# A change to a kernel

A Trainium2 kernel in raw Bass. Each change is traced through the code before it is run; then its result is given, and at the end why.

## The inputs

From the reference program:

~~~python
D_MODEL = 1024
BATCH = 1
SEQ = 512
DEPTH = 2
N_MIXERS = 2
N_CONV_LAYERS = (DEPTH + 1) // 2
N_SGU_LAYERS = DEPTH // 2
CONV_WIDTH = 3
SGU_WIDTH = 2 * D_MODEL
SGU_HEADS = 8
SGU_HEAD_DIM = SGU_WIDTH // SGU_HEADS
CHUNK = 128
N_EXPERTS = 16
N_GROUPS = 4
EXPERTS_PER_GROUP = N_EXPERTS // N_GROUPS
TOP_K = 2
EXPERT_FF = D_MODEL // 2
DEEPNORM_ALPHA = (2 * DEPTH) ** 0.25
DEEPNORM_BETA = (8 * DEPTH) ** -0.25
LN_EPS = 1e-5
kernel_name = 'hybrid_conv_sgu_grouped_moe_deepnorm'
_drawn_inputs = setup_inputs
def setup_inputs(seed: int = 0) -> dict:
    key = jax.random.key(seed)
    ks = jax.random.split(key, 20)
    f32 = jnp.float32
    D, E, F = D_MODEL, N_EXPERTS, EXPERT_FF
    nrm = lambda k, shape, scale: jax.random.normal(k, shape, f32) * scale
    return {
        'x': nrm(ks[0], (BATCH, SEQ, D), 1.0),
        'a_w_in': nrm(ks[1], (N_CONV_LAYERS, D, 3 * D), D ** -0.5),
        'a_conv_w': nrm(ks[2], (N_CONV_LAYERS, CONV_WIDTH, D), CONV_WIDTH ** -0.5),
        'a_w_out': nrm(ks[3], (N_CONV_LAYERS, D, D), D ** -0.5 * DEEPNORM_BETA),
        'b_w_in': nrm(ks[4], (N_SGU_LAYERS, D, 2 * SGU_WIDTH), D ** -0.5),
        'b_ln_g': 1.0 + nrm(ks[5], (N_SGU_LAYERS, SGU_WIDTH), 0.02),
        'b_ln_b': nrm(ks[6], (N_SGU_LAYERS, SGU_WIDTH), 0.02),
        'b_ws': nrm(ks[7], (N_SGU_LAYERS, SGU_HEADS, CHUNK, CHUNK), CHUNK ** -0.5),
        'b_bs': 1.0 + nrm(ks[8], (N_SGU_LAYERS, SGU_HEADS, CHUNK), 0.1),
        'b_w_out': nrm(ks[9], (N_SGU_LAYERS, SGU_WIDTH, D), SGU_WIDTH ** -0.5 * DEEPNORM_BETA),
        'router_w': nrm(ks[10], (D, E), D ** -0.5),
        'router_bias': nrm(ks[11], (E,), 0.01),
        'moe_w_gate': nrm(ks[12], (DEPTH, E, D, F), D ** -0.5),
        'moe_w_up': nrm(ks[13], (DEPTH, E, D, F), D ** -0.5),
        'moe_w_down': nrm(ks[14], (DEPTH, E, F, D), F ** -0.5 * DEEPNORM_BETA),
        'ln_mix_g': 1.0 + nrm(ks[15], (DEPTH, D), 0.02),
        'ln_mix_b': nrm(ks[16], (DEPTH, D), 0.02),
        'ln_ffn_g': 1.0 + nrm(ks[17], (DEPTH, D), 0.02),
        'ln_ffn_b': nrm(ks[18], (DEPTH, D), 0.02),
    }
def setup_inputs(seed=0):
    import zlib
    import numpy as np
    out = dict(_drawn_inputs(seed))
    spreads = {}
    factors = {'b_ln_g': 3.956, 'b_ln_b': 5.588}
    for name, (base, spread) in spreads.items():
        noise = np.random.default_rng([zlib.crc32(name.encode()), seed]).standard_normal(out[name].shape)
        drawn = base * np.exp(spread * noise) if base else spread * noise
        out[name] = __import__('jax').numpy.asarray(drawn.astype(out[name].dtype))
    for name, factor in factors.items():
        out[name] = (out[name] * factor).astype(out[name].dtype)
    return out
~~~

## The kernel

This version passes the check below. Parts that the changes do not touch are left out, as marked.

~~~python
import concourse.bass as bass
from concourse import mybir
from contextlib import ExitStack
F32 = mybir.dt.float32
F32R = mybir.dt.float32r
BF16 = mybir.dt.bfloat16
I32 = mybir.dt.int32
ALU = mybir.AluOpType
ACT = mybir.ActivationFunctionType
AX = mybir.AxisListType
P = 128
D = 1024
S = 512
NT = S // P
KD = D // P
BANK = 512
E = 16
T = 112
# ... lines 19 to 21 left out
KF = F // P
# ... lines 23 to 27 left out
KB = 1024
UN = 1024
RING = 8
# ... lines 31 to 75 left out
class Chain:
    def __init__(self, eng, sem):
        self.eng, self.sem, self.n, self.i, self.per = eng, sem, 0, 0, 0
    def post(self, ins):
        ins.then_inc(self.sem, 1)
        self.n += 1
    def sync(self):
        self.eng.wait_ge(self.sem, self.n if isinstance(self.i, int) else self.i * self.per + self.n)
    def step(self, ins):
        self.post(ins)
# ... lines 86 to 95 left out
def hybrid_decoder(nc, x, x_t, w_dense0, w_moe, w_dense1, conv_w, router_w, router_bias,
                   w_s, b_s, v_gain, v_bias, ln_par, out):
    ctx = ExitStack()
    with ctx:
# ... lines 100 to 113 left out
        hi = place("hi", [P, RING, UN], F32R)
        lo = place("lo", [P, RING, UN], F32R)
# ... lines 116 to 140 left out
        xgT_hi = place("xgT_hi", [P, KD, P], F32R, 16 * KB)
        xgT_lo = place("xgT_lo", [P, KD, P], F32R, 20 * KB)
        sgate = place("sgate", [P, F], F32, 24 * KB)
        hid = place("hid", [P, F], F32, 26 * KB)
        hT_hi = place("hT_hi", [P, KF, P], F32R, 28 * KB)
        hT_lo = place("hT_lo", [P, KF, P], F32R, 30 * KB)
        y_last = [[[place(f"y_last{l}_{q}_{part}", [P, D], F32R, o * KB) for part, o in zip(("hi", "lo"), offs)]
# ... lines 148 to 150 left out
        hT_last = [place(f"hT_last_{part}", [P, KF, P], F32R, o) for part, o in (("hi", 16 * KB), ("lo", 20 * KB))]
# ... lines 152 to 237 left out
        ps = ctx.enter_context(nc.psum_tensor("ps", [P, 8, BANK], F32))
# ... lines 239 to 348 left out
        def split_hi(act, n, step=0, i=0):
# ... lines 350 to 356 left out
            nc.scalar.activation(hi[:, s, :], flat(raw_units(n)), ACT.Copy).then_inc(hi_ready, 1)
        def wait_raw(eng, n):
            eng.wait_ge(raw_in[raw_slot(n) // 2], PAIRS[n] * 16)
        def split_lo(eng, n, step=0, i=0):
            s = slot_of(n)
            eng.wait_ge(hi_ready, at(LO, n, step, i))
            eng.tensor_tensor(lo[:, s, :], flat(raw_units(n)), hi[:, s, :], ALU.subtract).then_inc(lo_ready, 1)
        def passes(out_, a_hi, a_lo, b_hi, b_lo, first, last):
            nc.tensor.matmul(out_, a_hi, b_hi, start=first, stop=False)
            nc.tensor.matmul(out_, a_hi, b_lo, start=False, stop=False)
            return nc.tensor.matmul(out_, a_lo, b_hi, start=False, stop=last)
# ... lines 368 to 390 left out
        def rows_by_slot(chain, layer, es=slice(0, E)):
# ... lines 392 to 439 left out
        def overflow_pool(pool, layer, spare):
            o, load = over[layer], heavy(pool, layer)
            chain = Chain(pool, o.pool)
            def expert(turn, e):
                q = e + E * (turn - 1)
                src = idx[0:T, e:e + 1] if isinstance(e, int) else idx[0:T, bass.ds(e, 1)]
                chain.post(nc.gpsimd.tensor_copy(idx_col[0:T, 0:1], src))
# ... lines 447 to 560 left out
        def overflow_pe(pe, layer, load, soon, sum_by_slot, sum_half):
            o = over[layer]
            def expert(turn, e):
# ... lines 564 to 570 left out
                for k in range(EP):
# ... lines 572 to 581 left out
                    for u in range(2):
                        r = 2 * k + u
                        for h in range(2):
                            cols = slice(u * UN + h * BANK, u * UN + (h + 1) * BANK)
                            if r < GU:
                                ins = nc.tensor.matmul(ps[0:T, h, :], x_over[:, r, 0:T], w_over[layer][:, k % 2, cols],
                                                       start=(r == 0), stop=(r == GU - 1))
                            else:
                                ins = nc.tensor.matmul(ps[0:T, 2 + h, :], h_over[:, r - GU, 0:T], w_over[layer][:, k % 2, cols],
# ... lines 591 to 650 left out
                    step = 0 if isinstance(i, int) else 2 * EU
                    for k in range(GU // 2):
                        load_pair(gu0(layer, e + 1) + 2 * k, expert_pair(e + 1, i, k), step, i)
                    for k in range(DN // 2):
                        load_pair(dn0(layer, e) + 2 * k, expert_pair(e, i, GU // 2 + k), step, i)
                for k in range(GU // 2):
                    load_pair(gu0(layer, 0) + 2 * k, w_moe[layer, 0, k, :, :])
                turn(0)
                turn(1)
                with sp.Fori(0, 6) as i:
                    turn(2, i)
                    turn(3, i)
                turn(14)
                for k in range(DN // 2):
                    load_pair(dn0(layer, E - 1) + 2 * k, w_moe[layer, E - 1, GU // 2 + k, :, :])
            def sums(layer):
                def load(k, t):
                    sp.dma_start(Y[layer][k][t][:, :], y_rows[layer][k * S + t * P:k * S + (t + 1) * P, :]) \
                      .then_inc(tile1_in[k] if t else (first_in, second_in)[k][0], 16)
                wait_rows_out(sp, layer)
                for t in range(2 - layer):
                    if t == 1:
                        wait_lo(sp, dn0(layer, E - 1) + DN - 1)
                    for k in range(2):
                        load(k, t)
            experts(0)
            load_pair(V0, w_dense1[NC // 2, :, :])
            sums(0)
            for k in range(1, 8):
                load_pair(V0 + 2 * k, w_dense1[NC // 2 + k, :, :])
            for k in range(NC // 2):
                load_pair(U0 + 2 * k, w_dense1[k, :, :])
            for k in range(8):
                load_pair(SO0 + 2 * k, w_dense1[NC + k, :, :])
            experts(1)
            sums(1)
        @block.gpsimd
        def _(pool):
            chain = Chain(pool, pool_step)
            spare = pool.alloc_register("spare")
            for t_, v_ in ((eps, EPS), (ones_b, 1.0), (ones_f, 1.0), (warm, 1.0)):
                chain.post(nc.gpsimd.memset(t_[:, :], v_))
            chain.step(nc.gpsimd.memset(ch[:, 0:2], 0.0))
            chain.post(nc.gpsimd.affine_select(out=ident[:, :], in_=ones_f[:, :], compare_op=ALU.is_equal, fill=0.0,
                                               base=0, pattern=[[-1, P]], channel_multiplier=1))
            chain.post(nc.gpsimd.affine_select(out=tri[:, :], in_=ones_b[:, :], compare_op=ALU.is_ge, fill=0.0,
                                               base=0, pattern=[[1, P]], channel_multiplier=-1))
            chain.post(nc.gpsimd.affine_select(out=earlier[:, :, :],
                                               in_=ones_f[:, 0:G * G].rearrange("p (i j) -> p i j", i=G),
                                               compare_op=ALU.is_gt, fill=0.0,
                                               base=0, pattern=[[1, G], [-1, G]], channel_multiplier=0))
            chain.step(nc.gpsimd.iota(iota_i[:, :], pattern=[[1, P]], base=1, channel_multiplier=0))
            chain.step(nc.gpsimd.tensor_copy(iota_s[:, :], iota_i[:, :]))
            chain.step(nc.gpsimd.iota(iota_i[:, 0:NT], pattern=[[P, NT]], base=0, channel_multiplier=0))
            chain.step(nc.gpsimd.tensor_copy(tok_par[:, :, :, 0], iota_i[:, 0:NT, None].to_broadcast([P, NT, E])))
            chain.step(nc.gpsimd.iota(iota_i[:, 0:NT], pattern=[[0, NT]], base=0, channel_multiplier=1))
            chain.post(nc.gpsimd.tensor_copy(tok_par[:, :, :, 1], iota_i[:, 0:NT, None].to_broadcast([P, NT, E])))
            chain.step(nc.gpsimd.memset(tok_par[:, :, :, 2], 1.0))
            chain.step(nc.gpsimd.iota(iota_i[:, 0:E], pattern=[[1, E]], base=0, channel_multiplier=0))
            chain.step(nc.gpsimd.tensor_copy(e_num[:, :], iota_i[:, 0:E]))
            chain.step(nc.gpsimd.iota(iota_i[:, 0:1], pattern=[[0, 1]], base=S, channel_multiplier=1))
            chain.post(nc.gpsimd.tensor_copy(no_row[:, 0:1], iota_i[:, 0:1]))
            chain.step(nc.gpsimd.iota(iota_i[:, 1:2], pattern=[[0, 1]], base=-S, channel_multiplier=-1))
            nc.gpsimd.tensor_copy(no_row[:, 1:2], iota_i[:, 1:2]).then_inc(consts, 1)
            nc.gpsimd.memset(X[:, 0, :], 0.0).then_inc(consts, 1)
            pool.wait_ge(ws_in, 16)
            nc.gpsimd.affine_select(out=bsb[:, :, :], in_=ws_sum[:, :, :], compare_op=ALU.is_ge, fill=0.0,
                                    base=0, pattern=[[0, H], [-1, P]], channel_multiplier=1).then_inc(ws_masked, 1)
            def fetch(layer, c, i=0):
                e, b, n = plus(c, i), c % 2, plus(c + E * layer, i)
                if c + E * layer >= 2:
                    pool.wait_ge(xgT_ready, n - 1)
                    if gathers(layer, c) > 1:
                        pool.wait_ge(xg_in[b], 16 * (gathers(layer, c) - 1))
                gather(pool, b, idx[0:T, e:e + 1]).then_inc(xg_in[b], 16)
            def add_out(layer, c, i=0):
                e, b, n = plus(c, i), c % 2, plus(c + STORED * layer, i)
                pool.wait_ge(y_copied, n + 1)
                pool.wait_ge(slot_gate_ready, layer + 1)
                scatter(pool, layer, y[0:T, b, :], odx[0:T, e:e + 1]).then_inc(y_out[b], 16)
# ... lines 731 to 736 stand in the diff
                    fetch(layer, e)
                pool.wait_ge(idx_ready, 2 * layer + 2)
                def turn(e, i=0):
                    if e + 3 < E:
                        fetch(layer, e + 3, i)
                    if e:
                        add_out(layer, e - 1, i)
                pool.wait_ge(zero_out, 16 * 4)
                for e in range(STORED + 1):
                    turn(e)
                wait_rows_out(pool, layer)
                for t in range(2 - layer, NT):
                    pool.dma_start(X[:, t, :], y_rows[layer][t * P:(t + 1) * P, :], accum_op=ALU.add) \
                        .then_inc(first_in[t], 16)
                for t in range(2 - layer, NT):
                    pool.wait_ge(first_in[t], 16 if t == 1 else 16 * (layer + 1))
                    pool.dma_start(X[:, t, :], y_rows[layer][S + t * P:S + (t + 1) * P, :], accum_op=ALU.add) \
                        .then_inc(second_in[t], 16)
                    if layer == 0 and t == 2:
                        wait_lo(pool, V0 + 1)
                        pool.wait_ge(tile1_in[0], 16)
                        chain.step(nc.gpsimd.tensor_tensor(X[:, 1, :], X[:, 1, :], Y[0][0][1][:, :], ALU.add))
                        pool.wait_ge(tile1_in[1], 16)
                        nc.gpsimd.tensor_tensor(X[:, 1, :], X[:, 1, :], Y[0][1][1][:, :], ALU.add).then_inc(tile1_added, 1)
            experts(0)
            overflow_pool(pool, 0, spare)
            wait_rows_out(pool, 0)
            pool.wait_ge(sum_taken, 1)
            pool.dma_start(bsb[:, :, :].rearrange("p h i -> p (h i)"), b_s.partition_broadcast(P)).then_inc(bs_in, 16)
            pool.wait_ge(g_ready, 14)
            pool.dma_start(rgb[1][:, :], ln_par[1, 0, :, :].rearrange("g (k p) -> (g k) p", p=P)).then_inc(rgb_in[1], 16)
            experts(1)
            overflow_pool(pool, 1, spare)
            for t in range(NT - 1):
                pool.wait_ge(scaled, t + 1)
                pool.wait_ge(par_in, 32 * 4)
                nc.gpsimd.tensor_tensor(X[:, t, :], X[:, t, :], ffn_par[1][:, 1, :], ALU.add).then_inc(normed_p, 1)
        @block.scalar
        def _(act):
            preloads = Chain(act, act_step)
            def copy(o, i_):
                return nc.scalar.activation(o, i_, ACT.Copy)
            def preload(func):
                preloads.step(nc.scalar.activation(warm[:, :], eps[:, :], func))
            for c in range(4):
                act.wait_ge(xt_in[c], 16)
                copy(xT_hi[:, 2 * c:2 * c + 2, :], xT_raw[:, 2 * c:2 * c + 2, :]).then_inc(xt_hi, 1)
                if c == 0:
                    split_hi(act, 0)
            for n in (1, 2):
                split_hi(act, n)
            for o, i_ in ((rw[:, :, :], router_w), (rbias[:, :], router_bias.partition_broadcast(P)),
                          (cw[:, :, :], conv_w), (vg[:, :], v_gain), (vb[:, :], v_bias)):
                act.dma_start(o, i_).then_inc(small_in, 16)
            act.dma_start(rgb[0][:, :], ln_par[0, 0, :, :].rearrange("g (k p) -> (g k) p", p=P)).then_inc(rgb_in[0], 16)
            for n in range(3, CRING):
                split_hi(act, n)
            act.dma_start(ws_sum[:, :, :], w_s).then_inc(ws_in, 16)
            act.wait_ge(consts, 2)
            for l in (0, 1):
                for k in range(2):
                    act.dma_start(y_rows[l][k * S:(k + 1) * S, :].rearrange("(t p) d -> p t d", p=P),
                                  X[:, 0:1, :].to_broadcast([P, NT, D])).then_inc(zero_out, 16)
            def spatial_weights(dst):
                copy(dst[:, :, :].rearrange("p h i -> p (h i)"),
                     ps[:, 6:8, :].rearrange("p b n -> p (b n)")).then_inc(ws_copied, 1)
            def conv_tile(c, i, ahead):
                j = plus(c, i)
                for n in ahead[:-1]:
                    split_hi(act, n, CRING, i)
                act.wait_ge(unit_used, plus(3 * c + 3, i, 6))
                if c:
                    act.wait_ge(bz_ready, j)
                copy(cgate[:, :], ps[:, 3 * (c % 2) + 1, :]).then_inc(c_ready, 1)
                split_hi(act, ahead[-1], CRING, i)
                act.wait_ge(bz_ready, j + 1)
                copy(tile_of(bz_hi, j), z[:, :]).then_inc(bz_hi_ready, 1)
            conv_tile(0, 0, (6, 7, 8))
            act.wait_ge(ws_tr, 1)
            spatial_weights(wcT)
# ... lines 817 to 850 left out
            def experts(layer):
                m0 = E * layer
                def x_hi(c, i=0):
                    act.wait_ge(xgT_ready, plus(c + m0 + 1, i))
                    copy(xgT_hi[:, :, 0:T], slots(ps[:, 5:7, :])).then_inc(xgT_hi_ready, 1)
# ... lines 856 to 863 left out
                def h_hi(c, i=0, dst=hT_hi):
# ... lines 865 to 891 left out
                def last_turns():
# ... lines 893 to 897 left out
                    h_hi(E - 1, dst=hT_last[0])
# ... lines 899 to 1030 left out
        def _(dve):
# ... lines 1032 to 1071 left out
            def router_weights(layer):
# ... lines 1073 to 1076 left out
                chain.post(nc.vector.tensor_copy(scr[layer]["c2"][:, :], r_sum[layer][:, 1, :]))
# ... lines 1078 to 1088 left out
            def half_moments(t, h):
                chain.post(nc.vector.bn_stats(stats[:, h, :], X[:, t, h * BANK:(h + 1) * BANK]))
            def moments(q, t):
                for h in range(2):
                    chain.post(nc.vector.bn_stats(stats[:, h, :], X[:, t, h * BANK:(h + 1) * BANK]))
# ... lines 1094 to 1098 left out
            def norm(q, t, par, n_par, last_step=True, src=None, parts=1):
# ... lines 1100 to 1110 left out
                for c in range(parts):
                    cols = slice(c * n, (c + 1) * n)
                    nc.vector.scalar_tensor_tensor(out=X[:, t, cols], in0=X[:, t, cols], scalar=rstd[:, t:t + 1],
                                                   in1=par[:, 1, cols], op0=ALU.mult, op1=ALU.add).then_inc(normed, 1)
            def mixed(layer, t):
                def take(cols, src, n):
                    nc.vector.scalar_tensor_tensor(out=X[:, t, cols], in0=X[:, t, cols], scalar=ALPHA, in1=src,
# ... lines 1118 to 1142 left out
            def route(layer, t):
# ... lines 1144 to 1152 left out
                chain.post(nc.vector.tensor_tensor(scr[layer]["beats"][:, :, :, 0, :], other, mine, ALU.is_gt))
# ... lines 1154 to 1163 left out
                chain.post(nc.vector.tensor_tensor(scr[layer]["gbeats"][:, :, 0, :], other, mine, ALU.is_gt))
# ... lines 1165 to 1230 left out
            def experts(layer):
                m0 = E * layer
                def x_lo(c, i=0):
                    dve.wait_ge(xgT_hi_ready, plus(c + m0 + 1, i))
                    nc.vector.tensor_tensor(xgT_lo[:, :, 0:T], slots(ps[:, 5:7, :]), xgT_hi[:, :, 0:T], ALU.subtract) \
# ... lines 1236 to 1243 left out
                def h_lo(c, i=0, parts=(hT_hi, hT_lo)):
# ... lines 1245 to 1260 left out
                def last_turns():
# ... lines 1262 to 1266 left out
                    h_lo(E - 1, parts=hT_last)
                    def y_lo(q, cols, src):
                        dve.wait_ge(yl_hi_ready, 3 * layer + q)
                        last = min(q - 1, 1)
                        nc.vector.scalar_tensor_tensor(out=y_last[layer][last][1][0:T, cols], in0=src,
                                                       scalar=slot_gate[0:T, E - 2 + last:E - 1 + last],
                                                       in1=y_last[layer][last][0][0:T, cols], op0=ALU.mult,
# ... lines 1274 to 1304 left out
            def combine(layer):
# ... lines 1306 to 1314 left out
                def first_tile():
                    for h in range(2):
                        cols = slice(h * BANK, (h + 1) * BANK)
                        dve.wait_ge(sum_ready, SUMS[0] * layer + h + 1)
                        ins = nc.vector.tensor_tensor(X[:, 0, cols], X[:, 0, cols], ps[:, SB[layer][0] + h, :], ALU.add)
# ... lines 1320 to 1324 left out
                        chain.post(nc.vector.bn_stats(stats[:, h, :], X[:, 0, cols]))
# ... lines 1326 to 1334 left out
                def moments_of_sum(t):
                    for h in range(2):
                        dve.wait_ge(sum_ready, SUMS[0] + 2 * t + h + 1)
                        chain.post(nc.vector.bn_stats(stats[:, h, :], ps[:, SB[1][t] + h, :]))
# ... lines 1339 to 1368 left out
            def v_part(half, t, b):
                nb = 2 * half + b
                dve.wait_ge(v_copied, 2 * NT * half + 2 * t + b + 1)
                chain.post(nc.vector.bn_stats(v_parts[:, t, nb, :], V[:, 4 * nb:4 * nb + 4, t, :]))
# ... lines 1373 to 1380 left out
            for t in range(NT):
                ins = nc.vector.bn_aggr(mv[:, t, :], v_parts[:, t, :, :].rearrange("p a b -> p (a b)"))
                if t < NT - 1:
                    chain.post(ins)
# ... lines 1385 to 1441 left out
        def _(pe):
            def conv_tile(c, i=0):
# ... lines 1444 to 1446 left out
                for g in range(3):
# ... lines 1448 to 1450 left out
                    for k in range(KD):
# ... lines 1452 to 1454 left out
                        ins = passes(ps[:, 3 * (c % 2) + g, :], hi[:, s, w], lo[:, s, w], xT_hi[:, k, :], xT_lo[:, k, :],
# ... lines 1456 to 1489 left out
            def mix(layer, t, between):
# ... lines 1491 to 1497 left out
                for m, (k, h, n) in enumerate(steps):
                    s = slot_of(n)
                    if layer == 0:
# ... lines 1501 to 1508 left out
                        cols, bank = slice(h * BANK, (h + 1) * BANK), (6, 0)[t % 2] + h
                        last_of_unit = h == 1
                        first, last = k == 0, k == KD - 1
                    else:
# ... lines 1513 to 1515 left out
                        cols, bank = slice((k % 2) * BANK, (k % 2 + 1) * BANK), 4 + t
                        last_of_unit = k % 2 == 1
                        first, last = k == 0, k == NC - 1
                    ins = passes(ps[:, bank, :], a_hi, a_lo, hi[:, s, cols], lo[:, s, cols], first, last)
# ... lines 1520 to 1550 left out
                dst = ps[:, LGB[layer], 160:160 + E]
                for u in range(t):
                    nc.tensor.matmul(dst, ones_b[:, :], sel[:, u, :], start=(u == 0), stop=False)
                nc.tensor.matmul(dst, tri[:, :], sel[:, t, :], start=(t == 0), stop=True).then_inc(pos_ready, 1)
            def first_rows(layer, t):
                pe.wait_ge(normed, NORMS * layer + t + 1)
                pe.wait_ge(hot0_ready, NT * layer + t + 1)
                for k in range(KD):
                    ins = nc.tensor.matmul(ps[:, 5 + k // 4, (k % 4) * P:(k % 4) * P + T], X[:, t, k * P:(k + 1) * P],
                                           scr[layer]["hot0"][:, t, :], start=(t == 0 and k % 4 == 0), stop=(t == NT - 1),
                                           skip_group_check=True)
                if t == NT - 1:
                    ins.then_inc(xgT_ready, 1)
            def first_ids(layer, t):
                pe.wait_ge(hot_ready, 2 * NT * layer + t + 1)
                ins = sum_by_slot(hot[layer][t], IDA[layer], t, 0, 3, range(NA))
                if t == NT - 1:
                    ins.then_inc(ids_ready, 1)
            def counts(layer):
                for u in range(NT):
                    ins = nc.tensor.matmul(ps[:, LGB[layer], 192:192 + E], ones_b[:, :], sel[:, u, :],
                                           start=(u == 0), stop=(u == NT - 1))
                ins.then_inc(cnt_ready, 1)
            def sum_by_slot(onehot, bank, t, first, n, es=range(E)):
                for e in es:
                    ins = nc.tensor.matmul(ps[:, bank, n * e:n * (e + 1)], onehot[:, e, :],
                                           tok_par[:, t, e, first:first + n],
                                           start=(t == 0 and e == es[0]), stop=(t == NT - 1), skip_group_check=True)
                return ins
            def gates_to_slots(layer, t):
                if t == 0:
                    pe.wait_ge(gates_done, layer + 1)
                pe.wait_ge(hot_ready, 2 * NT * layer + NT + t + 1)
                ins = sum_by_slot(hot[layer][t], 7, t, 0, 7)
                if t == NT - 1:
                    ins.then_inc(gates_by_slot, 1)
            def mix_and_route(layer):
                def T_(t):
                    def f():
                        if layer == 0 and t == NT - 1:
                            turn_tile(t, TRB[layer], first_wait=lambda h: pe.wait_ge(mix_taken, NT + h))
                            return
                        pe.wait_ge(mix_taken, (NT + 1) * layer + t + 1)
                        turn_tile(t, TRB[layer])
                    return f
                L = lambda t: lambda: logits(layer, t)
                C = lambda t: lambda: positions(layer, t)
                mix(layer, 0, {})
                mix(layer, 1, {0: (T_(0),), 1: (L(0),)})
                mix(layer, 2, {0: (C(0), T_(1)), 1: (L(1),)})
                mix(layer, 3, {0: (C(1), T_(2)), 1: (L(2),)})
                positions(layer, 2)
                T_(3)()
                first_rows(layer, 0)
                logits(layer, 3)
                first_rows(layer, 1)
                first_ids(layer, 0)
                first_ids(layer, 1)
                first_rows(layer, 2)
                first_ids(layer, 2)
                positions(layer, 3)
                first_rows(layer, 3)
                first_ids(layer, 3)
            def experts(layer):
                m0 = E * layer
                def turn_x(c, i=0):
                    pe.wait_ge(xg_in[c % 2], plus(16 * gathers(layer, c), i, 16))
                    if c + m0:
                        pe.wait_ge(xgT_lo_ready, plus(c + m0, i))
                    for k in range(KD):
                        ins = nc.tensor.transpose(ps[:, 5 + k // 4, (k % 4) * P:(k % 4) * P + T],
                                                  xg[0:T, c % 2, k * P:(k + 1) * P], ident[0:T, 0:T])
                    ins.then_inc(xgT_ready, 1)
                def gate_up(c, step=0, i=0, between=None):
                    pe.wait_ge(xgT_lo_ready, plus(c + m0 + 1, i))
                    if c + m0:
                        pe.wait_ge(hid_ready, plus(c + m0, i))
                    for k in range(GU):
                        n = gu0(layer, c) + k
                        s = slot_of(n)
# ... lines 1631 to 1637 stand in the diff
                            between(k)
                def turn_h(c, i=0):
                    pe.wait_ge(hid_ready, plus(c + m0 + 1, i))
                    if c + m0:
                        pe.wait_ge(hT_lo_ready, plus(c + m0, i))
                    for k in range(KF):
                        ins = nc.tensor.transpose(ps[:, 4, k * P:k * P + T], hid[0:T, k * P:(k + 1) * P],
                                                  ident[0:T, 0:T])
                    ins.then_inc(hT_ready, 1)
                def down(c, step=0, i=0, units=range(DN)):
                    pe.wait_ge(hT_lo_ready, plus(c + m0 + 1, i))
                    if c + m0:
                        pe.wait_ge(y_copied, plus(c + STORED * layer, i))
                    for k in units:
                        n = dn0(layer, c) + k
                        s = slot_of(n)
# ... lines 1654 to 1660 stand in the diff
                    pe.wait_ge(xgT_lo_ready, E * (layer + 1))
                    pe.wait_ge(slot_gate_ready, layer + 1)
                    pe.wait_ge(hT_lo_ready, E * (layer + 1))
                    for h in range(2):
                        cols = slice(h * BANK, (h + 1) * BANK)
                        for k in range(DN):
# ... lines 1667 to 1673 stand in the diff
                        if h == 0:
                            ins.then_inc(half_done, 1)
                def turned_hot():
                    pe.wait_ge(xg_in[1], 16 * gathers(layer, 1))
                    pe.wait_ge(idx_ready, 2 * layer + 1)
                    pe.wait_ge(most_ready, layer + 1)
                    for q in range(2):
                        for t in range(NT):
                            ins = nc.tensor.matmul(ps[0:T, 2 + q, t * P:(t + 1) * P], hot[layer][t][:, E - 2 + q, 0:T],
                                                   ident_b[layer][:, :], start=True, stop=True)
                    ins.then_inc(hotT_in, 1)
                def turn(e, i=0):
                    step = 0 if isinstance(i, int) else 2 * EU
                    gate_up(e + 1, step, i)
                    turn_x(e + 2, i)
                    down(e, step, i)
                    turn_h(e + 1, i)
                def gate_up_first():
                    pe.wait_ge(xgT_hi_ready, m0 + 1)
                    pe.wait_ge(xgT_lo_ready, m0 + 1)
                    def product(k, h):
                        n = gu0(layer, 0) + k
                        return nc.tensor.matmul(ps[0:T, h, :], x0[:, k, 0:T], flat(raw_units(n))[:, h * F:(h + 1) * F],
                                                start=(k == 0), stop=(k == GU - 1))
                    for k in range(GU - 2):
                        wait_raw(pe, gu0(layer, 0) + k)
                        product(k, 0)
                        product(k, 1).then_inc(unit_used, 1)
                        if k == 4:
                            counts(layer)
                    turn_x(1)
                    wait_raw(pe, gu0(layer, 0) + GU - 1)
                    product(GU - 2, 0)
                    product(GU - 1, 0).then_inc(half_done, 1)
                    for k in (GU - 2, GU - 1):
                        product(k, 1).then_inc(unit_used, 1)
                gate_up_first()
                turn_h(0)
                gate_up(1, between=lambda k: gates_to_slots(layer, (k - 1) // 2) if k % 2 else None)
                turned_hot()
                turn_x(2)
                pe.wait_ge(hotT_ready, layer + 1)
                down(0)
                turn_h(1)
                turn(1)
                with pe.Fori(0, 6) as i:
                    turn(2, i)
                    turn(3, i)
                soon = pe.mark_branch_hint_location()
                gate_up(E - 1)
                down(E - 2, units=range(0, DN // 2))
                turn_h(E - 1)
                down(E - 2, units=range(DN // 2, DN))
                down_last()
                return soon
            def sum_half(layer, t, h, lasts=(0, 1)):
                for q in lasts:
                    for part in range(2):
                        ins = nc.tensor.matmul(ps[:, SB[layer][t] + h, :], hotT[layer][0:T, q, t * P:(t + 1) * P],
                                               y_last[layer][q][part][0:T, h * BANK:(h + 1) * BANK],
                                               start=(q == 0 and part == 0), stop=(q == 1 and part == 1))
                return ins
            def sum_of(layer, t):
                sum_half(layer, t, 0)
                return sum_half(layer, t, 1)
            def own_rows(t, h):
                nc.tensor.matmul(ps[:, SB[1][t] + h, :], ident[:, :], X[:, t, h * BANK:(h + 1) * BANK], start=False, stop=False)
            def sums_and_overflow(layer, soon):
                load = heavy(pe, layer)
                pe.wait_ge(yl_lo_ready, 3 * layer + 1)
                sum_half(layer, 0, 0, (0,))
                pe.wait_ge(yl_lo_ready, 3 * layer + 2)
                sum_half(layer, 0, 0, (1,)).then_inc(sum_ready, 1)
                sum_half(layer, 0, 1, (0,))
                pe.wait_ge(yl_lo_ready, 3 * layer + 3)
                sum_half(layer, 0, 1, (1,)).then_inc(sum_ready, 1)
                overflow_pe(pe, layer, load, soon, sum_by_slot, sum_half)
                if layer == 0:
                    for t in (1, 2):
                        sum_of(0, t).then_inc(sum_ready, 1)
# ... lines 1754 to 1768 left out
            def v_tile(half, t, between=None):
# ... lines 1770 to 1776 left out
                for b in range(2):
                    for m in range(4):
# ... lines 1779 to 1784 left out
                        for kk in range(2):
                            k, cols = 2 * m + kk, slice(kk * BANK, (kk + 1) * BANK)
                            ins = passes(ps[:, VB[half][t] + b, :], xT_hi[:, k, tok], xT_lo[:, k, tok],
                                         hi[:, s, cols], lo[:, s, cols], k == 0, k == KD - 1)
# ... lines 1789 to 1794 left out
            def u_tile(a):
# ... lines 1796 to 1799 left out
                for k in range(KD):
                    w = slice(k * P, (k + 1) * P)
                    ins = passes(ps[:, a % 4, :], hi[:, s, w], lo[:, s, w], xT_hi[:, k, :], xT_lo[:, k, :],
# ... lines 1803 to 1840 left out
            for m in range(8):
# ... lines 1842 to 1849 left out
                for kk in range(2):
                    k = 2 * m + kk
                    pe.wait_ge(g_lo_ready, k + 1)
                    for t in range(NT):
                        tok, cols = slice(t * P, (t + 1) * P), slice(kk * BANK, (kk + 1) * BANK)
                        a_hi, a_lo = (part[:, tok] for part in gated(k))
                        ins = passes(ps[:, t, :], a_hi, a_lo, hi[:, s, cols], lo[:, s, cols], k == 0, k == NC - 1)
# ... lines 1857 to 1866 left out
def kernel(**inputs):
# ... lines 1868 to 1872 left out
    cols = lambda w: w.reshape(KD, P, -1, P).transpose(2, 1, 0, 3).reshape(-1, P, UN)
    conv_in = cols(a["a_w_in"][0]).reshape(3, KD, P, UN).transpose(1, 0, 2, 3).reshape(N_CONV, P, UN)
# ... lines 1875 to 1878 left out
    w_dense1 = _pairs(np.concatenate([cols(b_in[:, :SGU]), blocks(b_in[:, SGU:]), blocks(a["b_w_out"][0])]))
# ... lines 1880 to 1883 left out
    data = {
        "x": x,
        "x_t": x.T.reshape(4, 2, P, S).transpose(0, 2, 1, 3).reshape(4, P, 2 * S),
        "w_dense0": w_dense0,
        "w_moe": w_moe,
        "w_dense1": w_dense1,
# ... lines 1890 to 1908 left out
~~~

## The check

Each version is built for the chip and then run in the instruction-level simulator with its race detector on. The run must end, and the outputs must be finite and agree with the reference within bounds. A version can fail by a data race, a semaphore race, a deadlock, NaN or inf, wrong values, a read of memory that it has not written, or a refusal by the build. The simulator fills memory that was never written with NaN and refuses most reads of bytes that still belong to an earlier tile. The race detector takes semaphore waits and drains, with what follows from them, as order. Queue order serves between TensorE's matmuls and transposes, except in the row-tile case below; on another engine it does not order a compute instruction's write after an earlier compute instruction's read, whatever the distance. It also counts as data races, when nothing orders them, two engines on one PSUM bank and 32-partition quadrant, reads included; two matmuls from different row tiles of one tiling mode into one bank and quadrant; and two Pool instructions in which different Q7 cores both read or both write the same 16 partitions, the cores being counted from each operand's start partition. A wait on an engine's compute instruction covers its earlier compute instructions. Most reads of SBUF or PSUM bytes last written under another tensor's name are refused, padding included.

## Change 1, to the kernel above

~~~diff
--- before.py
+++ after.py
@@ -731,6 +731,8 @@
             def experts(layer):
                 for t in range(NT):
                     pool.wait_ge(xrow_out[t], 16 * (layer + 1))
+                for side in (xgT_hi, xgT_lo, hT_hi, hT_lo):
+                    chain.post(nc.gpsimd.memset(side[:, :, T:P].bitcast(F32), 0.0))
                 chain.step(nc.gpsimd.tensor_copy(ident_b[layer][:, :], ident[:, :]))
                 pool.wait_ge(idx_ready, 2 * layer + 1)
                 for e in range(1, NA):
@@ -1631,7 +1633,7 @@
                         wait_lo(pe, n, step, i)
                         for h in range(2):
                             cols = slice(h * F, (h + 1) * F)
-                            ins = passes(ps[0:T, h, :], xgT_hi[:, k, 0:T], xgT_lo[:, k, 0:T], hi[:, s, cols], lo[:, s, cols],
+                            ins = passes(ps[:, h, :], xgT_hi[:, k, :], xgT_lo[:, k, :], hi[:, s, cols], lo[:, s, cols],
                                          k == 0, k == GU - 1)
                         ins.then_inc(unit_used, 1)
                         if between is not None:
@@ -1654,7 +1656,7 @@
                         wait_lo(pe, n, step, i)
                         for h in range(2):
                             cols = slice(h * BANK, (h + 1) * BANK)
-                            ins = passes(ps[0:T, 2 + h, :], hT_hi[:, k, 0:T], hT_lo[:, k, 0:T], hi[:, s, cols], lo[:, s, cols],
+                            ins = passes(ps[:, 2 + h, :], hT_hi[:, k, :], hT_lo[:, k, :], hi[:, s, cols], lo[:, s, cols],
                                          k == 0, k == DN - 1)
                         ins.then_inc(unit_used, 1)
                 def down_last():
@@ -1667,7 +1669,7 @@
                             n = dn0(layer, E - 1) + k
                             s = slot_of(n)
                             wait_lo(pe, n)
-                            ins = passes(ps[0:T, 6 + h, :], hT_last[0][:, k, 0:T], hT_last[1][:, k, 0:T], hi[:, s, cols],
+                            ins = passes(ps[:, 6 + h, :], hT_last[0][:, k, :], hT_last[1][:, k, :], hi[:, s, cols],
                                          lo[:, s, cols], k == 0, k == DN - 1)
                             if h == 1:
                                 ins.then_inc(unit_used, 1)
~~~

### Trace

1. The hunks, in order.
- Hunk 1, pool `experts`: adds four `memset`s of `side[:, :, T:P].bitcast(F32)` on `xgT_hi`, `xgT_lo`, `hT_hi`, `hT_lo`, columns 112:128, posted on `pool_step` after the `xrow_out[t]` waits.
- Hunk 2, `gate_up`: output `ps[0:T, h, :]` becomes `ps[:, h, :]` (banks 0, 1); stationary `xgT_hi/lo[:, k, :]`, M from 112 to 128.
- Hunk 3, `down`: the same for banks 2, 3 and `hT_hi/lo[:, k, :]`.
- Hunk 4, `down_last`: the same for banks 6, 7 and `hT_last[0/1][:, k, :]`.

2. Addresses, from the `place` lines. `xgT_hi` is [128, 8, 128] × 4 B = 4 KB at 16 KB, so 16–20 KB. `xgT_lo` covers 20–24 KB. `hT_hi` is placed at 28 KB and `hT_lo` at 30 KB, 2 KB apart, which gives KF = 4. `hT_last_hi` covers 16–18 KB and `hT_last_lo` 20–22 KB. The two `hT_last` tensors therefore alias the first halves of `xgT_hi` and `xgT_lo` under different names. No space is added.

3. Legality of the memsets. GpSimd writes SBUF only, partitions 0–127, with runs of 16 elements starting 448 B into each 512 B row, 4-byte aligned. Core k serves partitions 16k..16k+15 in each memset, and the four targets are disjoint. Whether the build accepts an F32 write into bytes later read as float32r: the Trainium skill does not say. That stays an open possibility.

4. Order of the memsets against their readers. The next pool line is `chain.step(nc.gpsimd.tensor_copy(ident_b[layer]...))`. The body of `step` beyond `self.post(ins)` is left out; `sync` waits for `self.n`, which now includes the four posts. Pool then runs `fetch(layer, e)` for e from 1, whose gather increments `xg_in[b]`. PE's `turn_x(1)` has `pe.wait_ge(xg_in[c % 2], ...)` and precedes `gate_up(1)` and `down(0)`. Expert 0's gate and up go through `gate_up_first`, which reads `x0[:, k, 0:T]` and is unchanged. If `step` syncs, the path memset → `pool_step` → gather → `xg_in[1]` → PE orders the padding before its first read. ACT's `x_hi` and DVE's `x_lo` write `[:, :, 0:T]` only, disjoint bytes.

5. Order of the memsets against earlier users of 16–24 KB and 28–32 KB. They are gated only by `pool.wait_ge(xrow_out[t], 16 * (layer + 1))`, 16 in layer 0 and 32 in layer 1. Which tensors overlay those offsets during mixing and routing is in lines left out, so a race with a routing scratch tensor can be neither shown nor excluded.

6. Wider PSUM writes. With M = 112 the output touches ⌈112/32⌉ = 4 quadrants, and M = 128 touches the same four. By the Trainium skill, "PSUM — Partial Sum Buffer", the zero region of a first matmul is the bank times the quadrants written, so `start=first` at k == 0 clears the same region as before. The bank × quadrant pairs are unchanged, so no new collision arises. Rows 112–127 of banks 0–3 receive zeros, since the stationary columns are zero. The printed consumers use `0:T`: `hid[0:T, ...]`, `y[0:T, b, :]`. Bank 7 is also used by `gates_to_slots`, and `down_last` keeps `pe.wait_ge(slot_gate_ready, layer + 1)` ahead of it.

7. `gate_up` and `down` by trip. `gate_up(1)`, k = 0..GU−1, reads `xgT_hi[:, k, 0:128]`: columns 0:112 come from `x_hi`, columns 112:128 from the memset, both under the name `xgT_hi`. Loop trips `turn(2, i)` and `turn(3, i)`, i = 0..5, and `gate_up(15)` read the same padding. Nothing printed rewrites it in between. `down(0)` through `down(14)` behave the same on `hT_hi/lo`. These reads are covered by writes under the right names.

8. `down_last`. Who writes `hT_last[*][:, k, 112:128]` under that name? The memset loop lists `(xgT_hi, xgT_lo, hT_hi, hT_lo)` and not `hT_last`. The writers are `h_hi(E - 1, dst=hT_last[0])` and `h_lo(E - 1, parts=hT_last)`. Their bodies are left out. Their source is bank 4, where `turn_h` writes only `ps[:, 4, k * P:k * P + T]`, and the siblings `x_hi` and `x_lo` write `[:, :, 0:T]`. The change itself memsets `hT_hi/lo[:, :, T:P]`, which is needed only if these same functions leave that padding alone. At layer 0, h = 0, k = 0, the first matmul reads `hT_last_hi[:, 0, 0:128]`. Bytes 16 KB + 448 to 16 KB + 512 are the same bytes as `xgT_hi[:, 0, 112:128]`. They hold 0.0 but were last written under `xgT_hi`. For k = 3 the alias is `xgT_hi[:, 3, 112:128]`, and `hT_last_lo` aliases `xgT_lo` likewise. The check refuses most reads of bytes last written under another tensor's name, padding included.

9. Weighing. The read in step 8 occurs on every schedule, in layer 0's `down_last`, and no printed line writes those bytes as `hT_last`. A build refusal (step 3) or a memset race (step 5) would come earlier, but each rests on unseen lines or unknown builder behaviour. The forecast is a refused read of `hT_last` padding that still belongs to `xgT_hi`.

Verdict before the run: it reads memory that it has not written, or goes out of bounds (chance of passing: 6 in 100).

### Result

The version read memory that it had not written, or went out of bounds.

~~~text
RuntimeError: Attempt to read data for sbuf tensor hT_last_hi_100 (id: 57) accessed memory that's potentially conflicting with
  - xgT_hi_82 (line 112, 
~~~

## Trying a fix

Step 8 found this fault: `hT_last_hi_100` reads columns 112:128, whose bytes still belong to `xgT_hi_82`; the message is cut after that name's line 112. The repair must zero both `hT_last` paddings under their own names, between `gate_up(E - 1)` and `down_last`.

~~~diff
--- before.py
+++ after.py
@@ -1267,4 +1267,7 @@
                     hidden(E - 1)
                     own_lo(n0 + 2 * DN - 1)
+                    dve.wait_ge(hid_ready, E * (layer + 1))
+                    for side in hT_last:
+                        nc.vector.memset(side[:, :, T:P].bitcast(F32), 0.0)
                     h_lo(E - 1, parts=hT_last)
                     def y_lo(q, cols, src):
~~~

`hid_ready` at 16 or 32 follows the last expert's gate and up products, so `xgT` is no longer read. The memsets precede `h_lo(E - 1)`, whose `hT_lo_ready` increment `down_last` awaits, likely covering them. Columns 112:128 are disjoint from the data writes, and no space is added. The main risk is step 5's race: the Pool memsets may meet an earlier tenant of 16 to 24 KB or 28 to 32 KB. Chance of passing: 66 in 100.

The patched version passed the check.

The pass confirms that zeros written under both `hT_last` names satisfy the check; it was not run on a chip. The patch removes the refused read and keeps every widened read, at the price of two small memsets and a wait on DVE. It only quiets the check: the bytes already held the pool memsets' zeros, and it writes the same zeros again under the `hT_last` names, so the products do not change. "The repair must zero both" holds only while `down_last` reads `hT_last[0][:, k, :]`. The `hid_ready` count rests on left-out lines, as does the cover by `h_lo`; the need for that wait, and the `hT_last_lo` memset, were not tested alone.

## Why change 1 failed

The deciding rule is the check's: most reads of bytes last written under another tensor's name are refused, padding included. In the original kernel the `0:T` slices kept this matmul off the padding.

On a chip (not run) only the checker likely objects: the bytes hold the memset's zeros, and by the Trainium skill, "TensorE: Matmul & The Clock Gate", a matmul computes `lhsT.T @ rhs`, so those columns reach only PSUM rows 112 to 127.

The trace in hindsight. Steps 2 and 8 decided it, and they hold. Step 5's "gated only" is false, though nothing turned on it: in both layers the pool queue has already passed `pool.wait_ge(ws_in, 16)`, and before `experts(1)` it also passes `wait_rows_out(pool, 0)`, `pool.wait_ge(sum_taken, 1)` and `pool.wait_ge(g_ready, 14)`. Step 8 rested on the left-out bodies of `h_hi` and `h_lo`; the message bears out its inference for `hT_last_hi` and says nothing of `hT_last_lo`. Step 4 rested on the left-out end of `step`, step 5 on left-out overlays. The patched version keeps the pool memsets and all the widened matmuls, so for the check it settles step 3 (the build accepts the `bitcast(F32)` memsets) and steps 4 and 5 (no race reported); it settles nothing about the chip.

To carry over. When a matmul's operand slice is widened into padding and memsets are added for it, list every tensor name in the widened reads and check that the last write of its padding before the read, by a memset or any other instruction, is under that name, above all for tensors whose bytes overlap another's.
